# A change to a kernel

A Trainium2 kernel in Tile. Each change is traced through the code before it is run; then its result is given, and at the end why.

## The inputs

From the reference program:

~~~python
D_MODEL = 1024
BATCH = 1
SEQ = 512
DEPTH = 1
D_MIX = D_MODEL
D_A = D_MIX // 2
D_B = D_MIX - D_A
N_HEADS_A = 8
HEAD_DIM_A = D_A // N_HEADS_A
N_GROUPS_B = 8
GROUP_DIM_B = D_B // N_GROUPS_B
CHUNK = 128
CONV_WIDTH = 31
D_IN = 2 * D_A + 2 * D_B
D_FF = -(-8 * D_MODEL // (3 * 256)) * 256
N_MOD = 6
EPS = 1e-6
DEPTH_2 = 2
HEAD_DIM = 64
FOX_HEADS = 8
NSA_HEADS = 8
NSA_KV_GROUPS = 2
NSA_GROUP_SIZE = NSA_HEADS // NSA_KV_GROUPS
CMP_BLOCK = 32
CMP_STRIDE = 16
SLC_BLOCK = 64
N_SELECT = 16
WINDOW = 512
Q_BLOCK = 128
POOL_WINDOWS = (2, 4, 8, 16)
POOL_GROUP = D_MODEL // len(POOL_WINDOWS)
FFN_HIDDEN = -(-8 * D_MODEL // (3 * 256)) * 256
RMS_EPS = 1e-6
NEG_INF = -1e30
BIG = 1e30
N_EVEN = (DEPTH_2 + 1) // 2
N_ODD = DEPTH_2 // 2
MIX_WIDTH = (FOX_HEADS + NSA_HEADS) * HEAD_DIM
KV_DIM = NSA_KV_GROUPS * HEAD_DIM
IN_COLS = sum(IN_SIZES)
_drawn_inputs = setup_inputs
def setup_inputs(seed=0):
    out = dict(first_inputs(seed))
    for name, value in second_inputs(seed + 1).items():
        if name != "x":
            out[name + "_2"] = value
    return out
def setup_inputs(seed=0):
    import zlib
    import numpy as np
    out = dict(_drawn_inputs(seed))
    spreads = {}
    factors = {'b_in': 4.644, 'a_ln_g': 4.483, 'a_ln_b': 8.0, 'b_conv_b': 4.27, 'b_gn_b': 6.684}
    for name, (base, spread) in spreads.items():
        noise = np.random.default_rng([zlib.crc32(name.encode()), seed]).standard_normal(out[name].shape)
        drawn = base * np.exp(spread * noise) if base else spread * noise
        out[name] = __import__('jax').numpy.asarray(drawn.astype(out[name].dtype))
    for name, factor in factors.items():
        out[name] = (out[name] * factor).astype(out[name].dtype)
    return out
~~~

## The kernel

This version passes the check below. Parts that the changes do not touch are left out, as marked.

~~~python
from collections import deque
from contextlib import ExitStack
import concourse.bass as bass
import concourse.tile as tile
from concourse import mybir
from concourse._compat import with_exitstack
F32 = mybir.dt.float32
F32R = mybir.dt.float32r
AF = mybir.ActivationFunctionType
OP = mybir.AluOpType
AX = mybir.AxisListType
PSUM = bass.MemoryType.PSUM
P = 128
S = 512
D = 1024
KD = 8
# ... lines 17 to 19 left out
HS = 256
EPS = 1e-6
HALVES = ((0, 256), (256, 512))
FULL = ((0, 512),)
NB = 41
@with_exitstack
def body(ctx: ExitStack, tc: tile.TileContext, I: dict, out, dbg=None):
    nc = tc.nc
    cp = ctx.enter_context(tc.tile_pool(name="cp", bufs=1))
    ar = ctx.enter_context(tc.tile_pool(name="ar", bufs=NB))
    tp = ctx.enter_context(tc.tile_pool(name="tp", bufs=1))
    ps = ctx.enter_context(tc.tile_pool(name="ps", bufs=1, space=PSUM))
    V, G, SC, TE = nc.vector, nc.gpsimd, nc.scalar, nc.tensor
    def A(name, dt=F32):
        return ar.tile([P, 2, S], dt, tag="m", name=name)
    def T(name="t"):
        return tp.tile([P, S], F32, tag="t", name=name, bufs=4)
    def SQ():
        return tp.tile([P, S], F32, tag="sq", name="sq", bufs=3)
    def ACC():
        return tp.tile([P, S], F32, tag="acc", name="acc", bufs=3)
    def small(w, name):
        return tp.tile([P, w], F32, tag=f"sm{w}", name=name, bufs=6)
    def MM():
        return ps.tile([P, S], F32, tag="mm", name="mm", bufs=4)
    def ST():
        return ps.tile([P, S], F32, tag="st", name="st", bufs=2)
    def AXP():
        return ps.tile([P, S], F32, tag="ax", name="ax", bufs=2)
    def act(o, i, f=AF.Identity, **kw):
        return SC.activation(o, i, f, **kw)
    def stt(o, a, s, b, op0, op1):
        return V.scalar_tensor_tensor(o, a, s, b, op0=op0, op1=op1)
    def tt(o, a, b, op):
        return V.tensor_tensor(o, a, b, op=op)
    def ts(o, a, s, op, s2=None, op2=None):
        if op2 is None:
            return V.tensor_scalar(o, a, s, None, op0=op)
        return V.tensor_scalar(o, a, s, s2, op0=op, op1=op2)
    def dump(name, tiles):
        if dbg is not None and name in dbg:
            for k, t in enumerate(tiles):
                nc.sync.dma_start(dbg[name][:, k, :], t)
    ident = cp.tile([P, P], F32, name="ident")
    ones = cp.tile([P, P], F32, name="ones")
    epsc = cp.tile([P, 1], F32, name="epsc")
    V.memset(ones, 1.0)
    V.memset(epsc, EPS)
    G.affine_select(ident, ones, pattern=[[-1, P]], compare_op=OP.is_equal, fill=0.0, base=0, channel_multiplier=1)
    vecs = {}
    def flat(apx):
# ... lines 71 to 137 stand in the diff
            def v(t):
                return fl(t).rearrange("p (k m) -> p k m", k=kt)
            raw = A("raw")
# ... lines 141 to 154 stand in the diff
            self.ahead(self.look)
            return r
        def take_(self):
# ... lines 158 to 163 stand in the diff
        W.plan([(0, P, 0, n, rows_of(w, k0, kt, c0, n))], kt, n)
    w_in = I["w_in"][0]
    for c in range(4):
        plan_cols(w_in, 0, 8, 1024 + c * P, P)
        plan_cols(w_in, 0, 8, 1536 + c * P, P)
    for g in range(2):
        for b in range(2):
            plan_cols(w_in, 4 * b, 4, 512 + g * HS, HS)
    for c in range(4):
# ... lines 173 to 185 stand in the diff
            plan_cols(up, 0, 8, m * P, P)
        def dn(m, k0, kts):
            for kt in kts:
                plan_cols(down, k0, kt, m * P, P)
                k0 += kt
        for m in range(KF0 + 1):
            gu(m)
        for m in range(KD - 1):
            dn(m, 0, (7, 7))
        for m in range(KF0 + 1, KF):
            gu(m)
        dn(KD - 1, 0, (7, 7))
        for m in range(KD):
            dn(m, KF0, (8,))
    plan_ffn(I["w_ffn_in"][0][:, :FF], I["w_ffn_in"][0][:, FF:], I["w_ffn_out"][0])
    awi = I["attn_w_in_2"][0]
    FQ, FK, FV, FFG, NQ, KC, VC, KS, VS, KW, VW, NG = 0, 512, 1024, 1536, 1544, 2056, 2184, 2312, 2440, 2568, 2696, 2824
    plan_cols(awi, 0, 8, KC, P)
    plan_cols(awi, 0, 8, VC, P)
    plan_cols(awi, 0, 8, KS, P)
    plan_cols(awi, 0, 8, KW, P)
    for k0, kt in ((0, 3), (3, 3), (6, 2)):
        W.plan([(0, P, 0, 128, rows_of(awi, k0, kt, VS, 128)), (0, P, 128, 256, rows_of(awi, k0, kt, VW, 128)),
                (0, P, 256, 264, rows_of(awi, k0, kt, FFG, 8)), (0, P, 264, 288, rows_of(awi, k0, kt, NG, 24))], kt, 288)
    for p in range(4):
        W.plan([(0, P, 0, 64, rows_of(awi, 0, 8, NQ + 64 * p, 64)), (0, P, 64, 128, rows_of(awi, 0, 8, NQ + 256 + 64 * p, 64))], 8, P)
    for p in range(4):
        plan_cols(awi, 0, 8, FQ + P * p, P)
        plan_cols(awi, 0, 8, FK + P * p, P)
    for g in range(2):
        for b in range(2):
            plan_cols(awi, 4 * b, 4, FV + g * HS, HS)
    awo = I["attn_w_out_2"][0]
    for m in range(8):
        cs = slice(m * P, (m + 1) * P)
        prt = [(0, P, 0, P, awo[0:512, cs].rearrange("(k p) m -> p k m", p=P), 4, 8)]
        for g in range(2):
            prt.append((64 * g, 64 * g + 64, 0, P, awo[512 + 256 * g:768 + 256 * g, cs].rearrange("(k p) m -> p k m", p=64), 0, 4))
        W.plan(prt, 8, P)
    plan_ffn(I["ffn_w_gate_2"][0], I["ffn_w_up_2"][0], I["ffn_w_down_2"][0])
    for g in range(4):
        W.plan([(0, P, 0, 256, I["pool_w_2"][0, g].rearrange("(k p) m -> p k m", p=P))], 2, 256)
    plan_ffn(I["ffn_w_gate_2"][1], I["ffn_w_up_2"][1], I["ffn_w_down_2"][1])
    def wk(slabs):
        for wh, wl, kt in slabs:
            for k in range(kt):
                yield wh[:, k], wl[:, k]
# ... lines 233 to 243 stand in the diff
                act(hh, t, AF.Copy, scale=scale)
                stt(hl, t, scale, hh.bitcast(F32), OP.mult, OP.subtract)
            elif shift is not None:
                act(hh, t, AF.Identity, bias=shift)
                stt(hl, t, shift, hh.bitcast(F32), OP.add, OP.subtract)
            else:
                act(hh, t, AF.Copy)
                tt(hl, t, hh.bitcast(F32), OP.subtract)
        def tok(self, k, i):
            return self.t[k][:, 0, i * P:(i + 1) * P], self.t[k][:, 1, i * P:(i + 1) * P]
    def mm_tile(o, op, slabs, c0, c1, k0=0):
        lst = list(wk(slabs))
        for k, (wh, wl) in enumerate(lst):
            op.mm3(o, k0 + k, wh, wl, c0, c1, k == 0, k == len(lst) - 1)
    def mm_tok(o, op, slabs, i):
        lst = list(wk(slabs))
        for k, (wh, wl) in enumerate(lst):
            th, tl = op.tok(k, i)
            TE.matmul(o, lhsT=th, rhs=wh, start=(k == 0), stop=False)
            TE.matmul(o, lhsT=tl, rhs=wh, start=False, stop=False)
            TE.matmul(o, lhsT=th, rhs=wl, start=False, stop=(k == len(lst) - 1))
    def rstd(acc, c0, c1, d):
        nt = (c1 - c0) // P
        pst = ST()
        for i in range(nt):
            TE.matmul(pst[:, i:i + 1], lhsT=acc[:, c0 + i * P:c0 + (i + 1) * P], rhs=ones[:, 0:1], start=True, stop=True)
        sd = small(4, "sd")
        act(sd[:, :nt], pst[:, :nt], AF.Sqrt, scale=1.0 / d, bias=epsc)
        rs = small(4, "rs")
# ... lines 273 to 287 stand in the diff
        else:
            q = SQ()
            act(q[:, c0:c1], src, AF.Square, **kw)
            tt(acc[:, c0:c1], acc[:, c0:c1], q[:, c0:c1], OP.add)
    def normed(hx, acc, c0, c1, g, shift):
        psb = stats(acc, c0, c1, D)
        for k in range(KD):
# ... lines 295 to 300 stand in the diff
        for i in range(4):
# ... lines 302 to 387 stand in the diff
            pst = ST()
            for i in range(nt):
                TE.matmul(pst[:, 2 * i:2 * i + 2], lhsT=q[:, i * P:(i + 1) * P],
                          rhs=blk.rearrange("p (e x) -> p e x", e=2)[:, :, 0], start=True, stop=True)
            sd = small(8, "sd8")
# ... lines 393 to 426 stand in the diff
    for g in range(2):
        sl = [W.take(), W.take()]
        for i in range(4):
            pv = MM()
            mm_tok(pv[:, :HS], hx, sl, i)
            t = T("vb")
# ... lines 433 to 441 stand in the diff
    vss = cp.tile([P, 4], F32, name="vss")
    for i in range(4):
        act(vt[i], vt[i], AF.Identity, bias=nmu[:, i:i + 1])
        q = SQ()
        act(q, vt[i], AF.Square, accum_out=vss[:, i:i + 1])
    act(vss, vss, AF.Sqrt, scale=1.0 / 512, bias=epsc)
    vrs = cp.tile([P, 4], F32, name="vrs")
    V.reciprocal(vrs, vss)
    uu = [A("uT"), A("uT")]
    uT = [uu[c // 2][:, c % 2] for c in range(4)]
    for c in range(4):
        sl = [W.take()]
# ... lines 454 to 509 stand in the diff
        left = {h: n_of for h in HALVES}
        for m, c0, c1 in seq:
            step(m, c0, c1)
            for h in HALVES:
                if c0 <= h[0] and h[1] <= c1:
                    left[h] -= 1
                    if left[h] == 0:
                        if h == HALVES[1]:
                            W.ahead(6)
                        close(*h)
    def lazy(per):
        cache = {}
        def get(m):
            if m not in cache:
                cache[m] = [W.take() for _ in range(per)]
            return cache[m]
        return get
    def gate_up_step(op, hid, get):
        def f(m, c0, c1):
            n = c1 - c0
            sl = get(m)
            if hid.t[m] is None:
                hid.t[m] = A("hid", F32R)
            pg, pu = MM(), MM()
            mm_tile(pg[:, :n], op, sl[:1], c0, c1)
            mm_tile(pu[:, :n], op, sl[1:], c0, c1)
            t = T("silu")
            act(t[:, :n], pg[:, :n], AF.Silu)
            p = T("prod")
# ... lines 539 to 545 stand in the diff
        for u in halved(range(3)):
# ... lines 547 to 552 stand in the diff
            dn0(m, o)
        for m in range(KD - 1):
            down0(m)
        for m in range(KF0 + 1, KF):
            gu(m, 0, S)
        down0(KD - 1)
        if mid is not None:
            mid()
        get2 = lazy(1)
        def down1(m, c0, c1):
            o = MM()
# ... lines 564 to 577 stand in the diff
            self.g, self.nxt = g, nxt
            self.accm = ACC()
            self.accx = None if last else ACC()
        def m(self, k, c0, c1):
            return self.mg[k // 2][:, k % 2, c0:c1]
        def close(self, c0, c1):
            psb = stats(self.accm, c0, c1, D)
            for k in range(0, KD, 2):
                t = T()
                for kk in range(k, k + 2):
                    stt(t[:, (kk - k) * HS:(kk - k + 1) * HS], self.m(kk, c0, c1), self.g[:, kk:kk + 1], psb, OP.mult, OP.mult)
                tt(X[:, k:k + 2, c0:c1], X[:, k:k + 2, c0:c1], t.rearrange("p (k t) -> p k t", k=2), OP.add)
                if self.accx is not None:
                    for kk in range(k, k + 2):
                        acc_sq(self.accx, kk == 0, X[:, kk, c0:c1], c0, c1)
            self.nxt(self.accx, c0, c1)
    def post_ffn(op, g, nxt, last=False, mid=None):
        st = {}
        def dn0(m, o):
            if "p" not in st:
                st["p"] = Post(g, nxt, last)
            act(st["p"].m(m, 0, S), o, AF.Copy)
        def dn1(m, o, c0, c1):
            p = st["p"]
            mv = p.m(m, c0, c1)
            tt(mv, mv, o, OP.add)
            acc_sq(p.accm, m == 0, mv, c0, c1)
        ffn(op, dn0, dn1, lambda c0, c1: st["p"].close(c0, c1), mid)
    def post_proj(mm, g, scale, nxt, one=False):
        p = Post(g, nxt)
        def step(m, c0, c1):
            o = MM()
            ov = o[:, :c1 - c0]
            mm(ov, m, c0, c1)
            if scale is None:
                act(p.m(m, c0, c1), ov, AF.Copy)
            else:
                act(p.m(m, c0, c1), ov, AF.Copy, scale=scale[:, m:m + 1])
            acc_sq(p.accm, m == 0, p.m(m, c0, c1), c0, c1)
        run(halved(range(KD)) if one else halved(range(4)) + halved(range(4, KD)), KD, step, p.close)
    nx = {}
    def to_norm(g, shift=None):
        nx["h"] = None
        def f(accx, c0, c1):
            if c0 == 0:
                nx["h"] = Opd(KD, "h")
            normed(nx["h"], accx, c0, c1, g, shift)
        return f
    accx = ACC()
    geto = lazy(1)
    def wout_step(m, c0, c1):
        o = MM()
        ov = o[:, :c1 - c0]
        mm_tile(ov, hy, geto(m), c0, c1)
# ... lines 632 to 644 stand in the diff
            stt(t[:, :n], X[:, k, c0:c1], gf[:, k:k + 1], psb, OP.mult, OP.mult)
# ... lines 646 to 652 stand in the diff
    ks, kw = kvt[:, 0], kvt[:, 1]
    t2 = A("t2")
    get4 = lazy(1)
    def evac_kv(m, o, c0, c1):
        if m >= 2:
            V.tensor_copy(kvt[:, m - 2, c0:c1], o)
            return
        rv = t2[:, m].rearrange("p (g t) -> p g t", g=2)
        ov = o.rearrange("p (t r) -> p r t", r=2)
        for g in range(2):
            for q in range(2):
                V.tensor_copy(rv[64 * q:64 * q + 64, g, c0 // 2:c1 // 2], ov[64 * g:64 * g + 64, q, :])
    for m, c0, c1 in halved(range(4)):
        o = MM()
        mm_tile(o[:, :HS], hu, get4(m), c0, c1)
        evac_kv(m, o[:, :HS], c0, c1)
    vsw = A("vsw")
    ffz = cp.tile([P, 4, 8], F32, name="ffz")
    gat = cp.tile([P, 4, 24], F32, name="gat")
    sl = [W.take() for _ in range(3)]
    for i in range(4):
        o = MM()
        mm_tok(o[:, :288], hu, sl, i)
        V.tensor_copy(vsw[:, i // 2, (i % 2) * HS:(i % 2 + 1) * HS], o[:, :HS])
        V.tensor_copy(ffz[:, i, :], o[:, 256:264])
        act(gat[:, i, :], o[:, 264:288], AF.Sigmoid)
    def pair_proj(dst, scale=None):
        o = MM()
        mm_tile(o, hu, [W.take()], 0, S)
        if scale is None:
            V.tensor_copy(dst, o)
        else:
            act(dst, o, AF.Copy, scale=scale)
    nqt = [A("nq"), A("nq")]
    nq = [nqt[p // 2][:, p % 2] for p in range(4)]
    for p in range(4):
        pair_proj(nq[p], -0.125)
    bfb = cp.tile([P, 8], F32, name="bfb")
    nc.scalar.dma_start(bfb, I["fox_b_f_2"].to_broadcast([P, 8]))
    lf = cp.tile([P, 4, 8], F32, name="lf")
    e1 = cp.tile([P, 4, 8], F32, name="e1")
    e2 = cp.tile([P, 4, 8], F32, name="e2")
    e3 = cp.tile([P, 4, 8], F32, name="e3")
    tt(ffz, ffz, bfb.unsqueeze(1).to_broadcast([P, 4, 8]), OP.add)
    ts(e1, ffz, 0.0, OP.min)
    ts(e2, ffz, 0.0, OP.max)
    tt(e2, e1, e2, OP.subtract)
    act(e2, e2, AF.Exp)
    ts(e3, e2, 1.0, OP.add)
    act(lf, e3, AF.Ln)
    tt(lf, e1, lf, OP.subtract)
    stt(e1, e3, 1.0, e2, OP.subtract, OP.subtract)
    V.reciprocal(e3, e3)
    tt(e1, e1, e3, OP.mult)
    tt(lf, lf, e1, OP.add)
    misc = A("misc")
    ut, crow = misc[:, 0], misc[:8, 1]
    G.memset(ut, 1.0)
    G.affine_select(ut[:, :P], ut[:, :P], pattern=[[1, P]], compare_op=OP.is_ge, fill=0.0, base=0, channel_multiplier=-1)
    pc = AXP()
    for j in range(4):
        TE.matmul(pc[:8, j * P:], lhsT=lf[:, j, :], rhs=ut[:, :S - j * P], start=(j == 0), stop=(j == 3))
    V.tensor_copy(crow, pc[:8, :])
    pt = AXP()
    for i in range(4):
        TE.transpose(pt[:, 8 * i:8 * i + 8], crow[:, i * P:(i + 1) * P], ident[:8, :8])
    nct = cp.tile([P, 4, 8], F32, name="nct")
    ts(nct.rearrange("p i h -> p (i h)"), pt[:, :32], -1.0, OP.mult)
    oneh = A("oneh")[:8].rearrange("p a (h x) -> p (a h) x", h=4)
# ... lines 722 to 724 left out
    G.iota(dist, pattern=[[-1, S]], base=384, channel_multiplier=1, allow_small_or_imprecise_dtypes=True)
    G.affine_select(dist, dist, pattern=[[-1, S]], compare_op=OP.is_ge, fill=1e33, base=384, channel_multiplier=1)
# ... lines 727 to 760 left out
    G.iota(dcm, pattern=[[P, 4], [-16, 32]], base=-31, channel_multiplier=1, allow_small_or_imprecise_dtypes=True)
    G.affine_select(dcm, dcm, pattern=[[P, 4], [-16, 32]], compare_op=OP.is_ge, fill=1e33, base=-31, channel_multiplier=1)
# ... lines 763 to 774 left out
        V.tensor_reduce(mn, lv, axis=AX.X, op=OP.min)
# ... lines 776 to 779 left out
        V.tensor_reduce(sm, lv, axis=AX.X, op=OP.add)
# ... lines 781 to 791 left out
    def parts(big_, sm_):
        f = big_.rearrange("p a c -> p (a c)")
        return [f[:, 0:512], f[:, 512:1024], sm_]
    def scores(u):
        q, k, r0, bias, gate = u
# ... lines 797 to 804 left out
        pv = [None] * 4
# ... lines 806 to 854 left out
        later.append(lambda p=p: pair_proj(fq[p], -0.125))
        later.append(lambda p=p: pair_proj(fk[p]))
# ... lines 857 to 868 left out
    for p in range(4):
        st = {}
# ... lines 871 to 895 left out
    for gi, (k, cmpb, p, br) in enumerate(groups):
# ... lines 897 to 900 left out
    def pv_pair(n):
        gi, bi, e, u, vf = units_[n]
        k, cmpb, p, br = groups[gi]
        first = bi == 0
# ... lines 905 to 938 left out
        G.iota(icnt, pattern=[[0, 4], [1, 16]], base=1, channel_multiplier=0, allow_small_or_imprecise_dtypes=True)
# ... lines 940 to 945 left out
        G.affine_select(bm, bm, pattern=[[0, 4], [1, HS]], compare_op=OP.is_ge, fill=0.0, base=0, channel_multiplier=-1)
# ... lines 947 to 956 left out
    def to_pool(accx, c0, c1):
        rs = rstd(accx, c0, c1, D)
# ... lines 959 to 984 left out
    def pool_mm(o, m, c0, c1):
        g, e = divmod(m, 2)
        wh, wl, _ = getp(g)[0]
        for kk in range(2):
            cs = slice(e * P, (e + 1) * P)
# ... lines 990 to 1021 left out
~~~

## The check

Each version is built for the chip and then run in the instruction-level simulator with its race detector on. The run must end, and the outputs must be finite and agree with the reference within bounds. A version can fail by a data race, a semaphore race, a deadlock, NaN or inf, wrong values, a read of memory that it has not written, or a refusal by the build. The simulator fills memory that was never written with NaN and refuses most reads of bytes that still belong to an earlier tile. Tile gives a tile its slot at its first write; tiles of one tag take their slots in the order in which the code first writes them, while other ready work may be reordered; a deadlock over slots is found when the kernel is built.

## Change 1, to the kernel above

~~~diff
--- before.py
+++ after.py
@@ -71,67 +71,68 @@
         n = len(apx.shape)
         letters = "abcde"[:n]
         return apx.rearrange(f"{' '.join(letters)} -> ({' '.join(letters)})") if n > 1 else apx
+    sel = cp.tile([P, 1], F32, name="sel")
+    V.tensor_reduce(sel, ident.rearrange("p (j r) -> p j r", j=4)[:, :, 0:1], axis=AX.XY, op=OP.add)
     def load_vecs(gi, grp):
-        rt = T("rowt")
+        rt = rows.rearrange("p a (s c) -> p (a s) c", c=P)[:, gi]
         r0 = 0
         for name, src, n in grp:
-            nc.scalar.dma_start(rt[r0:r0 + n, :P], flat(src).rearrange("(r p) -> r p", p=P))
+            nc.sync.dma_start(rt[r0:r0 + n, :P], flat(src).rearrange("(r p) -> r p", p=P))
             r0 += n
-        pt = AXP()
-        TE.transpose(pt[:, :r0], rt[:r0, :P], ident[:r0, :r0])
-        col = cp.tile([P, r0], F32, name=f"col{gi}")
-        V.tensor_copy(col, pt[:, :r0])
-        c0 = 0
-        for name, src, n in grp:
-            vecs[name] = col[:, c0:c0 + n]
-            c0 += n
-    load_vecs(0, [("c", I["c"], 8)])
+        def turn():
+            pt = ST()
+            TE.transpose(pt[:, :r0], rt[:r0, :P], ident[:r0, :r0])
+            col = cp.tile([P, r0], F32, name=f"col{gi}")
+            V.tensor_copy(col, pt[:, :r0])
+            c0 = 0
+            for name, src, n in grp:
+                vecs[name] = col[:, c0:c0 + n]
+                c0 += n
+        return turn
+    rows = A("rows")
+    turn_c = load_vecs(0, [("c", I["c"], 8)])
     xt = []
     for i in range(4):
         a = A("xtok")
-        nc.scalar.dma_start(a, I["x"][0, i * P:(i + 1) * P, :].rearrange("p (j c) -> p j c", j=2))
+        nc.sync.dma_start(a, I["x"][0, i * P:(i + 1) * P, :].rearrange("p (j c) -> p j c", j=2))
         xt.append(a)
+    turn_1 = load_vecs(1, [("norm1", I["norm1_g"], 8), ("adab", I["ada_b"], 48), ("b_in", I["b_in"], 16)])
     ada = I["ada_w"][0]
-    def ada_load(w, c0, eng):
+    def ada_load(w, c0):
         sl = []
         for ch in range(2):
             for b in range(2):
                 a = A("adaw").rearrange("p a c -> p (a c)").rearrange("p (k m) -> p k m", k=4)
                 cs = slice(c0 + ch * HS, c0 + (ch + 1) * HS)
-                eng.dma_start(a, w[b * S:(b + 1) * S, cs].rearrange("(k p) m -> p k m", p=P))
+                nc.sync.dma_start(a, w[b * S:(b + 1) * S, cs].rearrange("(k p) m -> p k m", p=P))
                 sl.append(a)
         return sl
-    ada0 = [ada_load(ada, S * p, nc.sync) for p in range(4)]
-    load_vecs(1, [("norm1", I["norm1_g"], 8), ("adab", I["ada_b"], 48), ("b_in", I["b_in"], 16)])
     cact = cp.tile([P, KD], F32, name="cact")
-    act(cact, vecs["c"], AF.Silu)
     c32 = cp.tile([P, KD, 32], F32, name="c32")
-    V.tensor_copy(c32, cact.unsqueeze(2).to_broadcast([P, KD, 32]))
     mod = cp.tile([P, 64], F32, name="mod")
-    def ada_pair(sl, col, bias):
-        pq = MM()
+    def ada_pair(sl, col, bias, bank=MM):
+        pq = bank()
         for ch in range(2):
             for b in range(2):
                 for j in range(4):
-                    TE.matmul(pq[32 * j:32 * j + 32, ch * HS:(ch + 1) * HS], lhsT=c32[:, 4 * b + j, :], rhs=sl[2 * ch + b][:, j, :],
-                              start=(b == 0), stop=(b == 1))
+                    yield TE.matmul(pq[32 * j:32 * j + 32, ch * HS:(ch + 1) * HS], lhsT=c32[:, 4 * b + j, :], rhs=sl[2 * ch + b][:, j, :],
+                                    start=(b == 0), stop=(b == 1))
         sb = T("adasb")
         act(sb, pq, AF.Copy)
         pt = ST()
         for j in range(4):
-            TE.transpose(pt[:, j * P:(j + 1) * P], sb[:, j * P:(j + 1) * P], ident)
-        rd = small(4, "rd")
-        V.tensor_reduce(rd, pt.rearrange("p (j q r) -> p j q r", j=4, q=4)[:, :, :, 0], axis=AX.X, op=OP.add)
-        tt(mod[:, col:col + 4], rd, bias, OP.add)
+            yield TE.matmul(pt[:, j:j + 1], lhsT=sb[:, j * P:(j + 1) * P], rhs=sel, start=True, stop=True)
+        tt(mod[:, col:col + 4], pt[:, :4], bias, OP.add)
     X = cp.tile([P, KD, S], F32, name="X")
     class Weights:
         def __init__(self, look):
             self.look = look
-            self.specs, self.ready, self.done = [], [], 0
+            self.specs, self.loaded, self.ready, self.done = [], [], [], 0
+            self.pool = False
         def plan(self, parts, kt, ncols):
-            self.specs.append((parts, kt, ncols))
-        def _emit(self):
-            parts, kt, ncols = self.specs[self.done]
+            self.specs.append((parts, kt, ncols, self.pool))
+        def load(self):
+            parts, kt, ncols, pool = self.specs[self.done]
             n = kt * ncols
             def fl(t):
                 return t.rearrange("p a c -> p (a c)")[:, :n]
@@ -141,14 +142,20 @@
             for (p0, p1, c0, c1, src, *ks) in parts:
                 k0, k1 = ks or (0, kt)
                 nc.sync.dma_start(v(raw)[p0:p1, k0:k1, c0:c1], src)
-            wh = A("wh", F32R)
-            wl = A("wl", F32R)
-            act(fl(wh), fl(raw), AF.Copy)
-            tt(fl(wl), fl(raw), fl(wh).bitcast(F32), OP.subtract)
-            self.ready.append((v(wh), v(wl), kt))
             self.done += 1
+            def split():
+                wh = A("wh", F32R)
+                wl = A("wl", F32R)
+                act(fl(wh), fl(raw), AF.Copy)
+                (G if pool else V).tensor_tensor(fl(wl), fl(raw), fl(wh).bitcast(F32), op=OP.subtract)
+                self.ready.append((v(wh), v(wl), kt))
+            self.loaded.append(split)
+        def _emit(self):
+            if not self.loaded:
+                self.load()
+            self.loaded.pop(0)()
         def ahead(self, n):
-            while self.done < len(self.specs) and len(self.ready) < n:
+            while (self.done < len(self.specs) or self.loaded) and len(self.ready) < n:
                 self._emit()
         def take(self):
             r = self.take_()
@@ -158,6 +165,7 @@
             self.ahead(1)
             return self.ready.pop(0)
     W = Weights(3)
+    W.pool = True
     def rows_of(w, k0, kt, c0, n):
         return w[k0 * P:(k0 + kt) * P, c0:c0 + n].rearrange("(k p) m -> p k m", p=P)
     def plan_cols(w, k0, kt, c0, n):
@@ -173,13 +181,7 @@
         plan_cols(w_in, 0, 8, c * P, P)
     for m in range(8):
         plan_cols(I["w_out"][0], 0, 8, m * P, P)
-    def plan_down(down, k0, k1):
-        for m in range(KD):
-            a = k0
-            while a < k1:
-                kt = min(7 if k1 - k0 == 14 else 8, k1 - a)
-                plan_cols(down, a, kt, m * P, P)
-                a += kt
+    W.pool = False
     def plan_ffn(gate, up, down):
         def gu(m):
             plan_cols(gate, 0, 8, m * P, P)
@@ -233,11 +235,13 @@
     class Opd:
         def __init__(self, n, name, lazy=False):
             self.t = [None if lazy else A(name, F32R) for _ in range(n)]
-        def mm3(self, o, k, wh, wl, c0, c1, start, stop):
+        def mm3s(self, o, k, wh, wl, c0, c1, start, stop):
             hh, hl = self.t[k][:, 0, c0:c1], self.t[k][:, 1, c0:c1]
-            TE.matmul(o, lhsT=wh, rhs=hh, start=start, stop=False)
-            TE.matmul(o, lhsT=wh, rhs=hl, start=False, stop=False)
-            TE.matmul(o, lhsT=wl, rhs=hh, start=False, stop=stop)
+            yield TE.matmul(o, lhsT=wh, rhs=hh, start=start, stop=False)
+            yield TE.matmul(o, lhsT=wh, rhs=hl, start=False, stop=False)
+            yield TE.matmul(o, lhsT=wl, rhs=hh, start=False, stop=stop)
+        def mm3(self, *a):
+            deque(self.mm3s(*a), maxlen=0)
         def put(self, k, t, c0, c1, shift=None, scale=None):
             hh, hl = self.t[k][:, 0, c0:c1], self.t[k][:, 1, c0:c1]
             if scale is not None:
@@ -273,15 +277,11 @@
         V.reciprocal(rs[:, :nt], sd[:, :nt])
         return rs
     def stats(acc, c0, c1, d):
-        n = c1 - c0
-        nt = n // P
         rs = rstd(acc, c0, c1, d)
-        dg = T("dg")
-        tt(dg[:, :n].rearrange("p (i t) -> p i t", i=nt), ident.unsqueeze(1).to_broadcast([P, nt, P]),
-           rs[:, :nt].unsqueeze(2).to_broadcast([P, nt, P]), OP.mult)
         psb = ST()
-        TE.matmul(psb[:, :n], lhsT=ones, rhs=dg[:, :n], start=True, stop=True)
-        return psb[:, :n]
+        for i in range((c1 - c0) // P):
+            TE.matmul(psb[:, i * P:(i + 1) * P], lhsT=rs[:, i:i + 1].to_broadcast([P, P]), rhs=ident, start=True, stop=True)
+        return psb[:, :c1 - c0]
     def acc_sq(acc, first, src, c0, c1, **kw):
         if first:
             act(acc[:, c0:c1], src, AF.Square, **kw)
@@ -295,6 +295,22 @@
             t = T()
             stt(t[:, :c1 - c0], X[:, k, c0:c1], g[:, k:k + 1], psb, OP.mult, OP.mult)
             hx.put(k, t[:, :c1 - c0], c0, c1, None if shift is None else shift[:, k:k + 1])
+    adaw = [None] * 4
+    W.load()
+    W.load()
+    for p in (0, 2):
+        adaw[p] = ada_load(ada, S * p)
+    W.load()
+    W.load()
+    for p in (1, 3):
+        adaw[p] = ada_load(ada, S * p)
+    turn_2 = load_vecs(2, [("cw", I["b_conv_w"], 124)])
+    turn_3 = load_vecs(3, [("norm2", I["norm2_g"], 8), ("normf", I["norm_f_g"], 8), ("conv_b", I["b_conv_b"], 4), ("gn_g", I["b_gn_g"], 4),
+                           ("gn_b", I["b_gn_b"], 4), ("ona", I["out_norm_a_g"], 4), ("onb", I["out_norm_b_g"], 4), ("lng", I["a_ln_g"], 4),
+                           ("lnb", I["a_ln_b"], 4), ("psc", I["pool_scale_2"], 8), ("adafb", I["ada_f_b"], 16), ("pe", I["nsa_cmp_pe_2"], 32)])
+    turn_c()
+    act(cact, vecs["c"], AF.Silu)
+    V.tensor_copy(c32, cact.unsqueeze(2).to_broadcast([P, KD, 32]))
     acc = ACC()
     for k in range(KD):
         pt = AXP()
@@ -302,86 +318,69 @@
             TE.transpose(pt[:, i * P:(i + 1) * P], xt[i][:, k // 4, (k % 4) * P:(k % 4 + 1) * P], ident)
         V.tensor_copy(X[:, k, :], pt)
         acc_sq(acc, k == 0, X[:, k, :], 0, S)
-    for p in range(4):
-        ada_pair(ada0[p], 4 * p, vecs["adab"][:, 4 * p:4 * p + 4])
-    W.ahead(4)
+    rsx = ACC()
+    act(rsx, stats(acc, 0, S, D), AF.Copy)
+    turn_1()
     g1 = cp.tile([P, KD], F32, name="g1")
-    stt(g1, mod[:, 8:16], 1.0, vecs["norm1"], OP.add, OP.mult)
     hx = Opd(KD, "h")
-    for c0, c1 in HALVES:
-        normed(hx, acc, c0, c1, g1, mod[:, 0:8])
-    dump("h1", [hx.t[k][:, 0].bitcast(F32) for k in range(KD)])
-    load_vecs(2, [("cw", I["b_conv_w"], 124)])
-    load_vecs(3, [("norm2", I["norm2_g"], 8), ("normf", I["norm_f_g"], 8), ("conv_b", I["b_conv_b"], 4),
-                  ("gn_g", I["b_gn_g"], 4), ("gn_b", I["b_gn_b"], 4), ("ona", I["out_norm_a_g"], 4), ("onb", I["out_norm_b_g"], 4),
-                  ("psc", I["pool_scale_2"], 8), ("adafb", I["ada_f_b"], 16), ("pe", I["nsa_cmp_pe_2"], 32)])
-    load_vecs(4, [("ng2", I["norm_g_2"], 64)])
-    c_vb = A("cvb")
-    c_vb2 = A("cvb2")
-    bvb, lng, lnb = c_vb[:, 0], c_vb[:, 1], c_vb2[:, 0]
-    nc.scalar.dma_start(bvb, I["b_in"][0:1, 512:1024].to_broadcast([P, S]))
-    nc.scalar.dma_start(lng, I["a_ln_g"].to_broadcast([P, S]))
-    nc.scalar.dma_start(lnb, I["a_ln_b"].to_broadcast([P, S]))
-    bs = c_vb2[:, 1].rearrange("p (h t) -> p h t", h=4)
-    for e in range(2):
-        srcb = I["a_spatial_b"][0].rearrange("(h e) t -> e h t", e=2)[e:e + 1].to_broadcast([64, 4, P])
-        nc.scalar.dma_start(bs[64 * e:64 * e + 64], srcb)
-    wsr = A("wsr")
-    wsT = A("wsT")
-    nc.scalar.dma_start(wsr.rearrange("p a (h s) -> p (a h) s", h=4), I["a_spatial_w"][0].rearrange("h t s -> t h s"))
-    G.affine_select(wsr, wsr, pattern=[[0, 8], [-1, P]], compare_op=OP.is_ge, fill=0.0, base=0, channel_multiplier=1)
-    for b in range(2):
-        pt = AXP()
-        for h in range(4):
-            TE.transpose(pt[:, h * P:(h + 1) * P], wsr[:, b, h * P:(h + 1) * P], ident)
-        act(wsT[:, b], pt, AF.Copy)
-    blk = cp.tile([P, P], F32, name="blk")
-    G.memset(blk, 0.0)
-    for e in range(2):
-        G.memset(blk[64 * e:64 * e + 64, 64 * e:64 * e + 64], 1.0 / 64)
+    def front(q):
+        ks = slice(4 * q, 4 * q + 4)
+        stt(g1[:, ks], mod[:, 8 + 4 * q:12 + 4 * q], 1.0, vecs["norm1"][:, ks], OP.add, OP.mult)
+        for k in range(4 * q, 4 * q + 4):
+            t = T()
+            stt(t, X[:, k], g1[:, k:k + 1], rsx, OP.mult, OP.mult)
+            hx.put(k, t, 0, S, mod[:, k:k + 1])
     bg = deque()
     def pump(n):
         for _ in range(min(n, len(bg))):
             bg.popleft()()
-    adaq = deque([(ada, 2048 + S * p, 16 + 4 * p, ("adab", 16 + 4 * p)) for p in range(8)] +
+    adaq = deque([(ada, S * p, 4 * p, ("adab", 4 * p)) for p in (4, 5, 6, 7, 8, 9, 10, 11)] +
                  [(I["ada_f_w"], S * p, 48 + 4 * p, ("adafb", 4 * p)) for p in range(4)])
     adal = deque()
     def ada_next(load):
         if load and adaq:
             w, c0, col, b = adaq.popleft()
-            adal.append((ada_load(w, c0, nc.sync), col, b))
+            adal.append((ada_load(w, c0), col, b))
         elif not load and adal:
             sl, col, (bn, b0) = adal.popleft()
-            ada_pair(sl, col, vecs[bn][:, b0:b0 + 4])
-    bin_ = vecs["b_in"]
-    cw = vecs["cw"].rearrange("p (t c) -> p t c", c=4)
+            deque(ada_pair(sl, col, vecs[bn][:, b0:b0 + 4]), maxlen=0)
+    blk = cp.tile([P, P], F32, name="blk")
+    G.memset(blk, 0.0)
+    for e in range(2):
+        G.memset(blk[64 * e:64 * e + 64, 64 * e:64 * e + 64], 1.0 / 64)
     accB = ACC()
     cv = [A("cv"), A("cv")]
     yb = [cv[c // 2][:, c % 2] for c in range(4)]
-    def conv(c, y, a1, c0, c1):
-        a0 = yb[c]
-        st = []
+    gl = [A("glu"), A("glu")]
+    glu = [gl[c // 2][:, c % 2] for c in range(4)]
+    def conv(c, c0, c1):
+        y = glu[c]
+        a = []
         def first():
-            ts(a0[:, c0:c1], y[:, c0:c1], cw[:, 30, c:c + 1], OP.mult, vecs["conv_b"][:, c:c + 1], OP.add)
-            a = max(c0, 1)
+            a.extend((AXP(), AXP()))
+            ts(a[0][:, c0:c1], y[:, c0:c1], cw[:, 30, c:c + 1], OP.mult, vecs["conv_b"][:, c:c + 1], OP.add)
+        def second():
+            b = max(c0, 1)
             if c0 == 0:
-                G.memset(a1[:, 0:1], 0.0)
-            ts(a1[:, a:c1], y[:, a - 1:c1 - 1], cw[:, 29, c:c + 1], OP.mult)
-        st.append(first)
+                V.memset(a[1][:, 0:1], 0.0)
+            ts(a[1][:, b:c1], y[:, b - 1:c1 - 1], cw[:, 29, c:c + 1], OP.mult)
+        st = [first, second]
         for lag in range(2, 31):
             def tap(lag=lag):
-                d = a0 if lag % 2 == 0 else a1
-                a = max(c0, lag)
-                stt(d[:, a:c1], y[:, a - lag:c1 - lag], cw[:, 30 - lag, c:c + 1], d[:, a:c1], OP.mult, OP.add)
+                d = a[lag % 2]
+                b = max(c0, lag)
+                stt(d[:, b:c1], y[:, b - lag:c1 - lag], cw[:, 30 - lag, c:c + 1], d[:, b:c1], OP.mult, OP.add)
             st.append(tap)
         def fin():
             n = c1 - c0
             nt = n // P
-            v = a0[:, c0:c1]
-            z = a1[:, c0:c1]
-            tt(v, v, z, OP.add)
+            v = yb[c][:, c0:c1]
+            act(v, a[0][:, c0:c1], AF.Copy)
+            tt(v, v, a[1][:, c0:c1], OP.add)
             pm = ST()
             TE.matmul(pm[:, :n], lhsT=blk, rhs=v, start=True, stop=True)
+            z_ = T("z")
+            z = z_[:, :n]
             tt(z, v, pm[:, :n], OP.subtract)
             q = SQ()
             act(q[:, :n], z, AF.Square)
@@ -393,34 +392,87 @@
             act(sd[:, :2 * nt], pst[:, :2 * nt], AF.Sqrt, bias=epsc)
             rs = small(8, "rs8")
             V.reciprocal(rs[:, :2 * nt], sd[:, :2 * nt])
-            pb = AXP()
-            for e in range(2):
-                dg = T("dgc")
-                tt(dg[:, :n].rearrange("p (i t) -> p i t", i=nt), ident.unsqueeze(1).to_broadcast([P, nt, P]),
-                   rs[:, :2 * nt].rearrange("p (i e) -> p i e", e=2)[:, :, e:e + 1].to_broadcast([P, nt, P]), OP.mult)
-                TE.matmul(pb[64 * e:64 * e + 64, :n], lhsT=ones[:, 0:64], rhs=dg[:, :n], start=True, stop=True)
+            pb = ST()
+            for i in range(nt):
+                for e in range(2):
+                    TE.matmul(pb[64 * e:64 * e + 64, i * P:(i + 1) * P], lhsT=rs[:, 2 * i + e:2 * i + e + 1].to_broadcast([P, 64]), rhs=ident,
+                              start=True, stop=True)
             tt(z, z, pb[:, :n], OP.mult)
             act(v, z, AF.Silu, scale=vecs["gn_g"][:, c:c + 1], bias=vecs["gn_b"][:, c:c + 1])
             acc_sq(accB, c == 0, v, c0, c1)
         st.append(fin)
         return st
-    for c in range(4):
+    def glu_out(c, pv, pg):
+        sg = T("sg")
+        act(sg, pg, AF.Sigmoid, bias=bin_[:, 12 + c:13 + c])
+        stt(glu[c], pv, bin_[:, 8 + c:9 + c], sg, OP.add, OP.mult)
+    def pinned(it):
+        for ins in it:
+            tc.keep_in_program_order(ins)
+    def wave1():
+        for h in ((0, 1), (2, 3)):
+            for k in range(4):
+                for x in h:
+                    wh, wl, _ = sl[x]
+                    yield from hx.mm3s(wave[x], k, wh[:, k], wl[:, k], 0, S, k == 0, False)
+    def first_wave():
+        w = wave1()
+        for p in (1, 3):
+            for n, ins in enumerate(ada_pair(adaw[p], 4 * p, vecs["adab"][:, 4 * p:4 * p + 4], AXP)):
+                yield ins
+                if n < 16 and n % 4 == 3:
+                    for _ in range(6):
+                        yield next(w)
+    def second_wave():
+        for x in range(4):
+            wh, wl, _ = sl[x]
+            for k in range(4, 8):
+                yield from hx.mm3s(wave[x], k, wh[:, k], wl[:, k], 0, S, False, k == 7)
+    W.ahead(2)
+    for p in (0, 2):
+        pinned(ada_pair(adaw[p], 4 * p, vecs["adab"][:, 4 * p:4 * p + 4], AXP))
+    front(0)
+    W.ahead(4)
+    sl = [W.take_() for _ in range(4)]
+    wave = [MM() for _ in range(4)]
+    pinned(first_wave())
+    front(1)
+    pinned(second_wave())
+    W.ahead(3)
+    bin_ = vecs["b_in"]
+    turn_2()
+    turn_3()
+    cw = vecs["cw"].rearrange("p (t c) -> p t c", c=4)
+    for c in range(2):
+        glu_out(c, wave[2 * c], wave[2 * c + 1])
+    for c in range(2):
+        bg.extend(conv(c, 0, S))
+    bvs = A("bvs")
+    bvb, bs = bvs[:, 0], bvs[:, 1]
+    nc.sync.dma_start(bvb, I["b_in"][0:1, 512:1024].to_broadcast([P, S]))
+    bs = bs.rearrange("p (h t) -> p h t", h=4)
+    for e in range(2):
+        nc.sync.dma_start(bs[64 * e:64 * e + 64], I["a_spatial_b"][0].rearrange("(h e) t -> e h t", e=2)[e:e + 1].to_broadcast([64, 4, P]))
+    wsr = A("wsr")
+    wsT = A("wsT")
+    nc.sync.dma_start(wsr.rearrange("p a (h s) -> p (a h) s", h=4), I["a_spatial_w"][0].rearrange("h t s -> t h s"))
+    G.affine_select(wsr, wsr, pattern=[[0, 8], [-1, P]], compare_op=OP.is_ge, fill=0.0, base=0, channel_multiplier=1)
+    turn_4 = load_vecs(4, [("ng2", I["norm_g_2"], 64)])
+    pump(6)
+    for c in (2, 3):
         sv, sg_ = [W.take()], [W.take()]
-        ya = A("glu")
-        y = ya[:, 0]
-        for c0, c1 in (HALVES if c == 0 else FULL):
-            n = c1 - c0
-            pv, pg = MM(), MM()
-            mm_tile(pv[:, :n], hx, sv, c0, c1)
-            mm_tile(pg[:, :n], hx, sg_, c0, c1)
-            sg = T("sg")
-            act(sg[:, :n], pg[:, :n], AF.Sigmoid, bias=bin_[:, 12 + c:13 + c])
-            stt(y[:, c0:c1], pv[:, :n], bin_[:, 8 + c:9 + c], sg[:, :n], OP.add, OP.mult)
-        bg.extend(conv(c, y, ya[:, 1], 0, S))
-        pump(12 if c else 0)
+        pv, pg = MM(), MM()
+        mm_tile(pv, hx, sv, 0, S)
+        pump(5)
+        mm_tile(pg, hx, sg_, 0, S)
+        glu_out(c, pv, pg)
+        pump(9)
         ada_next(True)
-        if c:
+        if c == 3:
             ada_next(False)
+    for c0, c1 in HALVES:
+        for c in (2, 3):
+            bg.extend(conv(c, c0, c1))
     vv = [A("vt"), A("vt")]
     vt = [vv[i // 2][:, i % 2] for i in range(4)]
     vsum = cp.tile([P, 4, 2], F32, name="vsum")
@@ -433,9 +485,20 @@
             tt(t[:, :HS], pv[:, :HS], bvb[:, g * HS:(g + 1) * HS], OP.add)
             act(vt[i][:, g * HS:(g + 1) * HS], t[:, :HS], AF.Gelu, accum_out=vsum[:, i, g:g + 1])
             pump(3)
-            if i % 2 == 1:
-                ada_next(False)
-                ada_next(True)
+        ada_next(False)
+        ada_next(True)
+    for b in range(2):
+        pt = ST()
+        for h in range(4):
+            TE.transpose(pt[:, h * P:(h + 1) * P], wsr[:, b, h * P:(h + 1) * P], ident)
+        act(wsT[:, b], pt, AF.Copy)
+    turn_4()
+    pr = ST()
+    for h in range(8):
+        hp, e = divmod(h, 2)
+        TE.matmul(pr[64 * e:64 * e + 64, hp * P:(hp + 1) * P], lhsT=ones[:, :64], rhs=wsT[:, h // 4, (h % 4) * P:(h % 4 + 1) * P], start=True, stop=True)
+    for hp in range(4):
+        stt(bs[:, hp], pr[:, hp * P:(hp + 1) * P], vecs["lnb"][:, hp:hp + 1], bs[:, hp], OP.mult, OP.add)
     nmu = cp.tile([P, 4], F32, name="nmu")
     V.tensor_reduce(nmu, vsum, axis=AX.X, op=OP.add)
     ts(nmu, nmu, -1.0 / 512, OP.mult)
@@ -454,56 +517,41 @@
         pu = MM()
         mm_tile(pu, hx, sl, 0, S)
         act(uT[c], pu, AF.Gelu, bias=bin_[:, c:c + 1])
-        stt(vt[c], vt[c], vrs[:, c:c + 1], lng, OP.mult, OP.mult)
-        tt(vt[c], vt[c], lnb, OP.add)
-        pump(6)
+        act(vt[c], vt[c], AF.Copy, scale=vrs[:, c:c + 1])
+        pump(7)
         ada_next(False)
-        ada_next(True)
+        if c < 2:
+            ada_next(True)
     accA = ACC()
     for hp in range(4):
-        pm = AXP()
+        pm = MM()
         for c in range(4):
             for e in range(2):
                 h = 2 * hp + e
                 TE.matmul(pm[64 * e:64 * e + 64, c * P:(c + 1) * P], lhsT=vt[c][:, h * 64:h * 64 + 64],
                           rhs=wsT[:, h // 4, (h % 4) * P:(h % 4 + 1) * P], start=True, stop=True)
         t = T("sp")
-        tt(t.rearrange("p (c t) -> p c t", c=4), pm.rearrange("p (c t) -> p c t", c=4),
-           bs[:, hp].unsqueeze(1).to_broadcast([P, 4, P]), OP.add)
+        stt(t.rearrange("p (c t) -> p c t", c=4), pm.rearrange("p (c t) -> p c t", c=4), vecs["lng"][:, hp:hp + 1],
+            bs[:, hp].unsqueeze(1).to_broadcast([P, 4, P]), OP.mult, OP.add)
         tt(uT[hp], uT[hp], t, OP.mult)
         acc_sq(accA, hp == 0, uT[hp], 0, S)
         pump(4)
-        ada_next(False)
-        ada_next(True)
     dump("ya", uT)
-    hy = Opd(KD, "hy")
-    for c0, c1 in HALVES:
-        psb = stats(accA, c0, c1, 512)
-        for k in range(4):
-            t = T()
-            stt(t[:, :HS], uT[k][:, c0:c1], vecs["ona"][:, k:k + 1], psb, OP.mult, OP.mult)
-            hy.put(k, t[:, :HS], c0, c1)
-        pump(6)
-        ada_next(False)
-        ada_next(True)
-    while bg:
-        pump(8)
-        ada_next(False)
-        ada_next(True)
-    while adal or adaq:
-        ada_next(True)
-        ada_next(False)
-    dump("yb", yb)
     g2 = cp.tile([P, KD], F32, name="g2")
     stt(g2, mod[:, 32:40], 1.0, vecs["norm2"], OP.add, OP.mult)
     gf = cp.tile([P, KD], F32, name="gf")
-    stt(gf, mod[:, 56:64], 1.0, vecs["normf"], OP.add, OP.mult)
-    for c0, c1 in HALVES:
-        psb = stats(accB, c0, c1, 512)
+    hy = Opd(KD, "hy")
+    def hy_put(k0, acc_, src, g, c0, c1):
+        psb = stats(acc_, c0, c1, 512)
         for k in range(4):
             t = T()
-            stt(t[:, :HS], yb[k][:, c0:c1], vecs["onb"][:, k:k + 1], psb, OP.mult, OP.mult)
-            hy.put(4 + k, t[:, :HS], c0, c1)
+            n = c1 - c0
+            stt(t[:, :n], src[k][:, c0:c1], g[:, k:k + 1], psb, OP.mult, OP.mult)
+            hy.put(k0 + k, t[:, :n], c0, c1)
+    hy_put(0, accA, uT, vecs["ona"], *HALVES[0])
+    pump(max(0, len(bg) - 64))
+    hy_put(4, accB, yb, vecs["onb"], *HALVES[0])
+    hy_put(0, accA, uT, vecs["ona"], *HALVES[1])
     def halved(ms):
         return [(m, c0, c1) for c0, c1 in HALVES for m in ms]
     def run(seq, n_of, step, close, before_b=None):
@@ -539,7 +587,7 @@
             tt(p[:, :n], t[:, :n], pu[:, :n], OP.mult)
             hid.put(m, p[:, :n], c0, c1)
         return f
-    def ffn(op, dn0, dn1, close, mid=None):
+    def ffn(op, dn0, dn1, close, mid=None, each=None):
         hid = Opd(KF, "hid", lazy=True)
         get = lazy(2)
         gu = gate_up_step(op, hid, get)
@@ -547,6 +595,8 @@
             gu(*u)
         for m in range(3, KF0 + 1):
             gu(m, 0, S)
+            if each is not None:
+                each(m)
         def down0(m):
             o = MM()
             mm_tile(o, hid, [W.take(), W.take()], 0, S)
@@ -564,14 +614,14 @@
             mm_tile(o[:, :c1 - c0], hid, get2(m), c0, c1, KF0)
             dn1(m, o[:, :c1 - c0], c0, c1)
         run([(m, 0, S) for m in range(3)] + halved(range(3, KD)), KD, down1, close)
-    def plain_ffn(op, gate, nxt):
+    def plain_ffn(op, gate, nxt, each):
         accx = ACC()
         def dn0(m, o):
             stt(X[:, m], o, gate[:, m:m + 1], X[:, m], OP.mult, OP.add)
         def dn1(m, o, c0, c1):
             stt(X[:, m, c0:c1], o, gate[:, m:m + 1], X[:, m, c0:c1], OP.mult, OP.add)
             acc_sq(accx, m == 0, X[:, m, c0:c1], c0, c1)
-        ffn(op, dn0, dn1, lambda c0, c1: nxt(accx, c0, c1))
+        ffn(op, dn0, dn1, lambda c0, c1: nxt(accx, c0, c1), each=each)
     class Post:
         def __init__(self, g, nxt, last=False):
             self.mg = [A("mg") for _ in range(4)]
@@ -632,13 +682,22 @@
         stt(X[:, m, c0:c1], ov, mod[:, 16 + m:17 + m], X[:, m, c0:c1], OP.mult, OP.add)
         acc_sq(accx, m == 0, X[:, m, c0:c1], c0, c1)
     n2 = to_norm(g2, mod[:, 24:32])
-    run(halved(range(4)) + halved(range(4, KD)), KD, wout_step, lambda c0, c1: n2(accx, c0, c1))
+    def wout_close(c0, c1):
+        n2(accx, c0, c1)
+        if c0 == 0:
+            hy_put(4, accB, yb, vecs["onb"], *HALVES[1])
+    def wout_pump(m, c0, c1):
+        wout_step(m, c0, c1)
+        pump(8)
+    run(halved(range(KD)), KD, wout_pump, wout_close)
+    dump("yb", yb)
     dump("x1", [X[:, k] for k in range(KD)])
     ng2 = vecs["ng2"].rearrange("p (l i k) -> p l i k", l=2, i=4)
     def to_block2(accx, c0, c1):
         psb = stats(accx, c0, c1, D)
         if c0 == 0:
             nx["h"], nx["acc"] = Opd(KD, "h"), ACC()
+            stt(gf, mod[:, 56:64], 1.0, vecs["normf"], OP.add, OP.mult)
         for k in range(KD):
             t = T()
             n = c1 - c0
@@ -646,7 +705,12 @@
             act(X[:, k, c0:c1], t[:, :n], AF.Identity, bias=mod[:, 48 + k:49 + k])
             acc_sq(nx["acc"], k == 0, X[:, k, c0:c1], c0, c1)
         normed(nx["h"], nx["acc"], c0, c1, ng2[:, 0, 0], None)
-    plain_ffn(nx["h"], mod[:, 40:48], to_block2)
+    def ada_rest(m):
+        if m < 9:
+            ada_next(True)
+        if 3 < m < 10:
+            ada_next(False)
+    plain_ffn(nx["h"], mod[:, 40:48], to_block2, ada_rest)
     dump("xf", [X[:, k] for k in range(KD)])
     hu = nx["h"]
     kvt = A("kvt")
~~~

### Trace

1. Hunks in order.
- `sel`; `load_vecs` fills slot `gi` of `rows` (tag m), transpose deferred into ST; `ada_pair` becomes a generator with a bank choice and a `sel` matmul; `Weights` splits into `load` and `split`.
- `_emit`/`ahead` use `loaded`; `wl` is made on G when `pool`.
- `W.pool = True` for the w_in and w_out plans.
- `plan_down` removed.
- `mm3s` generator.
- `stats`: broadcast `rs` as lhsT, `ident` as rhs.
- Early loads: 4 raw slabs, `adaw[0..3]`, groups 2 and 3.
- `rsx` (tag acc), `front`; conv accumulators move to AXP.
- `pb` in ST; pinned waves on 4 MM banks; `bvs`; new pump counts.
- `wsT` via ST; `pr` row sums into `bs`.
- Layer-norm gain and bias moved after the spatial matmul; `hy_put`.
- `each` hook (three hunks); `wout_close`/`wout_pump`, `gf` moved; `ada_rest`.

2. `rows` views as 8 slots of 128 columns; `gi` runs 0..4. Row counts are 8, 72, 124, 100 (8+8+7×4+8+16+32) and 64, all within 128. `turn` reads only `rt[:r0, :P]`, the rows the DMAs wrote. Name order: `turn_c` precedes `vecs["c"]`; `turn_1()` precedes `front` and `bin_`; `turn_2/3` precede `cw` and the first `pump(6)`; `turn_4()` precedes `ng2`.

3. `sel[p]` sums `ident[p, 0/32/64/96]`, so it is 1 where p%32 = 0. `pt[m, j] = Σ_p sb[p, 128j+m]·sel[p]` adds one row per quadrant, the same four terms as the removed transpose and reduce. An fp32 matmul with one output column already appears in `rstd`. The `tt` reads exactly `pt[:, :4]`, and it is traced when the generator is exhausted, which `pinned`, `enumerate` and `deque` all do.

4. Does `next(w)` run dry or leave matmuls behind? n = 3, 7, 11, 15 give 4×6 = 24 per p, 48 in all; `wave1` yields 2×4×2×3 = 48. Do interleaved groups clear each other's bits? The Trainium skill, PSUM — Partial Sum Buffer, says a start clears only its own bank on the quadrants written. `pq` is in AXP and each `wave[x]` has its own MM bank, started at k = 0 and continued with `start=False` for k = 4..7. Within `pq`, ch 0 ends before ch 1 starts. No group is broken.

5. `front(0)` reads `mod[0:4]` and `mod[8:12]`, written by p = 0, 2 just before. `front(1)` reads `mod[4:8]` and `mod[12:16]`, written by p = 1, 3 in `first_wave`. With all four MM banks held, pinned work needs only AXP, ST and T. Each pinned matmul depends on earlier-traced work, so program order adds no cycle. The definition of `keep_in_program_order` is not printed. Slabs 0..3 are columns 1024, 1536, 1152, 1664, matching `glu_out(c, wave[2c], wave[2c+1])`.

6. ada queue, 12 entries, as loaded/done:
- after c = 2: 1/0; after c = 3: 2/1; after the g loop: 4/3.
- uT loop: 5/4, 6/5, 6/6, and the last call finds `adal` empty.
- Done so far are p = 4..9, `mod[16:40]`, covering the gate 16:24, shift 24:32 and `g2` 32:40.
- `dn(m, 0, (7, 7))` implies KF0 = 14 (its line is left out), so `ada_rest` sees m = 3..14: loads at 3..8, runs at 4..9, six each.
`mod[40:48]` is first read in `dn0`, after that loop; `mod[48:64]` and `gf` are read in `to_block2`. All are written first.

7. Pump count; one conv is 2+29+1 = 32 steps. 64 queued, −6−14−14 = 30; +128 = 158; −24 = 134; −28 = 106; −16 = 90; `pump(26)` leaves 64, exactly half 1 of c = 2, 3. So `hy_put(4, …, HALVES[0])` finds `yb` and `accB` half 0 complete. Half 0 of w_out pumps 8×8 = 64 inside `step`, before `close`; `wout_close` then writes `hy[4..7]` half 1 before the first half-1 step. `accB` is first written at full width by c = 0.

8. Conv in PSUM. The Trainium skill, PSUM — Partial Sum Buffer, allows VectorE 4-byte writes and one PSUM tensor input. Each tap has `y` in SBUF and `d` in PSUM; `fin` splits the sum into an `act` from `a[0]` and a `tt` with `a[1]`. The memset moved from G to V, as a PSUM target requires. `a[1][:, 0:1]` is zeroed for c0 = 0; for c0 = 256, b = 256 covers the whole range. AXP has 2 slots: while `bg` is non-empty the other printed users are ST (`wsT`, `pb`, `pr`, turns) or MM (`pm`, `ada_next`), and each `first` follows the previous `fin`. In ST, `pm` is freed by the subtract before `pb` needs a slot.

9. Tag m, 41 slots. New peak: `halved(range(KD))` keeps all 8 w_out slabs. At the m = 7 take: hy 8, slabs 16, look-ahead 6, raw 1, cv 2, `gl[1]` 1 = 34. At the half-0 close, raw and `gl[1]` are free and `Opd "h"` adds 8: 8+16+6+2+8 = 40, one under the limit. `hx`, `vt`, `uu`, `bvs`, `wsr`, `wsT` and `rows` have had their last reads, and `adal` is empty. Half 1 takes nothing new until `W.ahead(6)`, when hy and the slabs are done.
Other points: start 1+4+4+16 = 25 plus at most 12; v phase about 33; FFN at m = 8 is 8+9+8+11 = 36.

10. Tag acc, 3 slots: `acc` ends at `stats`, `rsx` at `front(1)`. `accB`, `accA` and `accx` make three at most.

11. Values. `psb[m, n] = Σ_k rs[k]·ident[k, n] = rs[n]`, one single-shot matmul per column block; `pb` does the same per 64-partition half with `rs[2i+e]`. For the spatial path, Σ_s W(v·g+b) = g·pm + b·Σ_s W. `pr[64e.., hp]` is Σ_s `wsT`, and channel 128·hp+p is column `hp` of `lng` and `lnb`. `bs` is DMA-written on both halves before the `stt`, and `vrs[:, c]` still scales token chunk c.

12. New operands. The G subtract touches SBUF only, which GpSimd can reach; whether it may write float32r, the Trainium skill does not say. The broadcast lhsT keeps a normal partition step with a zero free step; on that for a stationary operand the Trainium skill does not say either. Both stay open as build risks with no printed line against them. No removed block held a manual wait, and moving DMAs to `nc.sync` leaves ordering to tile dependencies.

13. Weighing: no printed line yields a certain fault. Open risks, in the order they would be met, are a build refusal (step 12), then a slot deadlock at 40 of 41 (step 9). The riskiest new access is the half-1 read of `hy[4..7]`, closed by `hy_put(4, accB, yb, vecs["onb"], *HALVES[1])` after 64 pumped steps. The version is expected to pass.

Verdict before the run: it passes the check (chance of passing: 70 in 100).

### Result

The version passed the check.

## Why change 1 passed

A near version deadlocked:

~~~text
DeadlockException: Deadlock detected!
Tile mm_398 (needed by I-399, InstMatmult from kernel.py::117) is waiting for a slot of tag 'mm' (without tag= or offset=, a tile's tag is its name) of pool 'ps' (bufs=4); all of that tag's slots are held by mm_346, mm_347, mm_348, mm_349.
If the tiles on a line above must be live at the same time, raise bufs= for their tag or give some of them another tag.
  line 1062, in kernel: with tile.TileContext(nc) as tc:
~~~

From that version to this one (the hunks that bear on the fault; 4 others are left out):

~~~diff
--- before.py
+++ after.py
@@ -110,16 +111,16 @@
     c32 = cp.tile([P, KD, 32], F32, name="c32")
     mod = cp.tile([P, 64], F32, name="mod")
-    def ada_pair(sl, col, bias):
-        pq = MM()
+    def ada_pair(sl, col, bias, bank=MM):
+        pq = bank()
         for ch in range(2):
             for b in range(2):
                 for j in range(4):
-                    TE.matmul(pq[32 * j:32 * j + 32, ch * HS:(ch + 1) * HS], lhsT=c32[:, 4 * b + j, :], rhs=sl[2 * ch + b][:, j, :],
-                              start=(b == 0), stop=(b == 1))
+                    yield TE.matmul(pq[32 * j:32 * j + 32, ch * HS:(ch + 1) * HS], lhsT=c32[:, 4 * b + j, :], rhs=sl[2 * ch + b][:, j, :],
+                                    start=(b == 0), stop=(b == 1))
         sb = T("adasb")
         act(sb, pq, AF.Copy)
         pt = ST()
         for j in range(4):
-            TE.matmul(pt[:, j:j + 1], lhsT=sb[:, j * P:(j + 1) * P], rhs=sel, start=True, stop=True)
+            yield TE.matmul(pt[:, j:j + 1], lhsT=sb[:, j * P:(j + 1) * P], rhs=sel, start=True, stop=True)
         tt(mod[:, col:col + 4], pt[:, :4], bias, OP.add)
     X = cp.tile([P, KD, S], F32, name="X")
@@ -322,6 +325,4 @@
     hx = Opd(KD, "h")
     def front(q):
-        for p in (q, q + 2):
-            ada_pair(adaw[p], 4 * p, vecs["adab"][:, 4 * p:4 * p + 4])
         ks = slice(4 * q, 4 * q + 4)
         stt(g1[:, ks], mod[:, 8 + 4 * q:12 + 4 * q], 1.0, vecs["norm1"][:, ks], OP.add, OP.mult)
@@ -406,18 +407,37 @@
         act(sg, pg, AF.Sigmoid, bias=bin_[:, 12 + c:13 + c])
         stt(glu[c], pv, bin_[:, 8 + c:9 + c], sg, OP.add, OP.mult)
+    def pinned(it):
+        for ins in it:
+            tc.keep_in_program_order(ins)
+    def wave1():
+        for h in ((0, 1), (2, 3)):
+            for k in range(4):
+                for x in h:
+                    wh, wl, _ = sl[x]
+                    yield from hx.mm3s(wave[x], k, wh[:, k], wl[:, k], 0, S, k == 0, False)
+    def first_wave():
+        w = wave1()
+        for p in (1, 3):
+            for n, ins in enumerate(ada_pair(adaw[p], 4 * p, vecs["adab"][:, 4 * p:4 * p + 4], AXP)):
+                yield ins
+                if n < 16 and n % 4 == 3:
+                    for _ in range(6):
+                        yield next(w)
+    def second_wave():
+        for x in range(4):
+            wh, wl, _ = sl[x]
+            for k in range(4, 8):
+                yield from hx.mm3s(wave[x], k, wh[:, k], wl[:, k], 0, S, False, k == 7)
+    W.ahead(2)
+    for p in (0, 2):
+        pinned(ada_pair(adaw[p], 4 * p, vecs["adab"][:, 4 * p:4 * p + 4], AXP))
     front(0)
     W.ahead(4)
     sl = [W.take_() for _ in range(4)]
     wave = [MM() for _ in range(4)]
-    for q in range(2):
-        if q:
-            front(1)
-            W.ahead(3)
-        for o, (wh, wl, _) in (zip(wave, sl) if q else ()):
-            for k in range(4, 8):
-                hx.mm3(o, k, wh[:, k], wl[:, k], 0, S, False, k == 7)
-        for k in (() if q else range(4)):
-            for o, (wh, wl, _) in zip(wave, sl):
-                hx.mm3(o, k, wh[:, k], wl[:, k], 0, S, k == 0, False)
+    pinned(first_wave())
+    front(1)
+    pinned(second_wave())
+    W.ahead(3)
     bin_ = vecs["b_in"]
     turn_2()
~~~

The easiest break was the MM pool during the two waves. `wave = [MM() for _ in range(4)]` fills tag `mm` (`bufs=4`) and keeps it until `glu_out` reads the tiles, after k = 4..7. Those matmuls read `hx.t[4..7]`, which `front(1)` makes from `mod[4:8]` and `mod[12:16]`, the output of `ada_pair` for p = 1 and 3.

The rule comes from the message and the code: a tile waits while all slots of its tag are held, so work that the holders still depend on cannot take a slot of that tag while they hold them all. The `AXP` argument in `first_wave`, taken by `pq = bank()`, keeps it right: `pq` uses tag `ax`, free until the conv steps are pumped.

In the near version `front(1)` called `ada_pair` with `pq = MM()` after k = 0..3 had written all four `wave` tiles. The message shows `mm_398` waiting on `mm_346`, `mm_347`, `mm_348` and `mm_349`: line 117, counted from the near diff's hunk at line 110, is the matmul into `pq` in `ada_pair`. The first such call after the `wave` tiles are written is p = 1, and the four holders are those tiles. Tile finds this while building, so no program results.

`pq = MM()` was safe in the earlier passing kernel, and the default is safe in `ada_next`, because the `mm` tiles traced before each call are read out without that call's `mod` columns. Changing the bank alone in the near version: not run.

The trace in hindsight. Steps 4 and 5 decided it: `pq` in AXP, and "pinned work needs only AXP, ST and T" while four MM banks are held. The counts hold on recount: 48 interleaved matmuls, 64 steps left in `bg`, 40 of 41 slots. Step 13 named the `hy[4..7]` read as riskiest; the near run points to the MM slots.

The result settles that the build accepts the float32r subtract on G and the broadcast `lhsT`, and that tag m does not deadlock; chip behaviour is not run. Step 5 rested on the unprinted `keep_in_program_order`, step 6 on an inferred KF0, and step 9's "about 33" and "at most 12" were estimates.

To carry over. When a change holds accumulation tiles open across other work, count them against the tag's `bufs`. Then check that nothing their remaining matmuls depend on allocates from the same tag.
